# A change to a kernel

A Trainium2 kernel in raw Bass. Each change is traced through the code before it is run; then its result is given, and at the end why.

## The inputs

From the reference program:

~~~python
D_MODEL = 1024
BATCH = 1
SEQ = 256
DEPTH = 2
N_A = DEPTH // 2
N_B = DEPTH - N_A
D_FF = 2816
D_RNN = 1280
N_GATE_BLOCKS = 5
GATE_BW = D_RNN // N_GATE_BLOCKS
CONV_WIDTH = 4
LRU_C = 8.0
N_HEADS = 16
HEAD_DIM = D_MODEL // N_HEADS
DILATION_PAIRS = ((128, 1), (512, 4), (2048, 16))
N_GROUPS = len(DILATION_PAIRS)
DEEPNORM_ALPHA = float((2 * DEPTH) ** 0.25)
DEEPNORM_BETA = float((8 * DEPTH) ** -0.25)
LN_EPS = 1e-5
NEG_INF = -1e30
N_META = 16
CHUNK = 128
PAD = (-N_META) % CHUNK
RET_HEADS = 4
RET_DK = 48
RET_DV = 96
RET_QK = RET_HEADS * RET_DK
RET_W = RET_HEADS * RET_DV
POOL_WINDOWS = (2, 4, 8, 16)
POOL_GROUP = 64
POOL_W = len(POOL_WINDOWS) * POOL_GROUP
FOX_HEADS = 6
FOX_DH = 64
FOX_W = FOX_HEADS * FOX_DH
D_MIX = RET_W + POOL_W + FOX_W
IN_SPLITS = (RET_QK, RET_QK, RET_W, RET_W, POOL_W, FOX_W, FOX_W, FOX_W, FOX_HEADS)
D_IN = sum(IN_SPLITS)
D_FF_2 = -(-8 * D_MODEL // (3 * 256)) * 256
ROPE_BASE = 10000.0
NEG_INF_2 = -1e30
def setup_inputs(seed=0):
    out = dict(first_inputs(seed))
    for name, value in second_inputs(seed + 1).items():
        if name != "x":
            out[name + "_2"] = value
    return out
def setup_inputs(seed=0):
    import zlib
    import numpy as np
    out = dict(_drawn_inputs(seed))
    spreads = {}
    factors = {'rg_conv_b': 5.294,
     'rg_gate_b': 8.0,
     'ln_emb_g_2': 5.212,
     'ln_emb_b_2': 5.05,
     'ret_gn_g_2': 8.0,
     'ln1_g_2': 3.87,
     'ln1_b_2': 3.765,
     'ln2_g_2': 4.111,
     'ln2_b_2': 3.903}
    for name, (base, spread) in spreads.items():
        noise = np.random.default_rng([zlib.crc32(name.encode()), seed]).standard_normal(out[name].shape)
        drawn = base * np.exp(spread * noise) if base else spread * noise
        out[name] = __import__('jax').numpy.asarray(drawn.astype(out[name].dtype))
    for name, factor in factors.items():
        out[name] = (out[name] * factor).astype(out[name].dtype)
    return out
~~~

## The kernel

This version passes the check below. Parts that the changes do not touch are left out, as marked.

~~~python
import numpy as np
import concourse.bass as bass
from concourse import mybir
P = 128
D = 1024
KD = D // P
SEQ = 256
META = 16
TOK = SEQ + META
FF = 2816
KF = FF // P
HALF_F = KF // 2
RNN = 1280
KR = RNN // P
# ... lines 15 to 17 left out
U_BEHIND = {("u", 2): (0,), ("u", 3): (1,), ("u", 4): (2,), ("u", 5): (3,), ("u", 6): (4, 5), ("u", 7): (6,), ("u", 8): (7,),
            ("u", 9): (8,), ("gate", 3): (9,)}
RG_VECTOR = [("y", m) for m in range(1, 6)]
H_PARTS = ((0, 5), (5, 8), (8, 10))
CONV = 4
HEADS = 16
GROUPS = 3
PAIRS = HEADS // 2
HD = 64
DILATIONS = ((128, 1), (512, 4), (2048, 16))
SCORES = P + SEQ
RET_HEADS, RET_DK, RET_DV = 4, 48, 96
HALF_DK = RET_DK // 2
POOL_WINDOWS = (2, 4, 8, 16)
POOL_PAD = max(POOL_WINDOWS)
FOX_HEADS, FOX_W = 6, 384
LOGIT_ROW = RET_DV
# ... lines 35 to 40 stand in the diff
CHUNK = HALF_F * P
QT = (112, 96, 64)
QT_AT = (0, 112, 208)
KEY_COLS = tuple(TOK - a for a in QT_AT)
KEY_AT = (0, TOK, TOK + KEY_COLS[1])
KEYS_ALL = sum(KEY_COLS)
FOX_COLS = tuple(a + n for a, n in zip(QT_AT, QT))
FOX_AT = (0, FOX_COLS[0], FOX_COLS[0] + FOX_COLS[1])
FOX_SCORES = sum(FOX_COLS)
MIX_K = RET_HEADS + 2 + 3
WIN_TILES = 22
ROT0, VR0, GATE0, POOL0, FOX0 = 0, 4, 7, 11, 13
N_LN = 11
C_G, C_B = 0, N_LN * KD
C_CW = 2 * N_LN * KD
C_CB = C_CW + CONV * KR
C_GB = C_CB + KR
# ... lines 58 to 94 left out
def build(nc, x_in, meta_in, par_in, con_in, bias_in, con2_in, poolw_in, weights, out):
    fp32, fp32r = mybir.dt.float32, mybir.dt.float32r
    ALU, ACT = mybir.AluOpType, mybir.ActivationFunctionType
    AX = mybir.AxisListType
    stages = plan()
    by_name = {st.name: st for st in stages}
    first = -(-nc.sbuf_base // 32) * 32
    slab_bytes = nc.sbuf_usable_end - first - 64
    slab = nc.sbuf_tensor("slab", [P, slab_bytes // 4], fp32)
    slab.__enter__()
    cursor = [first]
    def place(name, free, dtype=fp32):
        t = nc.alloc_sbuf_tensor_at(name, [P, *free], dtype, offset=cursor[0])
        cursor[0] += -(-4 * int(np.prod(free)) // 32) * 32
        assert cursor[0] <= first + slab_bytes, name
        return t
    raw = [place(f"raw{i}", [CHUNK]) for i in range(SLOTS)]
    whi = [place(f"whi{i}", [CHUNK], fp32r) for i in range(SLOTS)]
    wlo = [place(f"wlo{i}", [CHUNK], fp32r) for i in range(SLOTS)]
    x_hi = place("x_hi", [KD, TOK], fp32r)
    x_lo = place("x_lo", [KD, TOK], fp32r)
    ax = place("ax", [KD, TOK])
    r_at = cursor[0]
    r = place("r", [KD, TOK])
    sq_at = cursor[0]
    sq = place("sq", [KD, TOK])
    hhi_at = cursor[0]
    h_hi = place("h_hi", [KF, TOK], fp32r)
    hlo_at = cursor[0]
    h_lo = place("h_lo", [KF, TOK], fp32r)
    con = place("con", [3 * P])
    ident, ones_d, ones_head = con[:, 0:P], con[:, P:2 * P], con[:, 2 * P:3 * P]
    par = place("par", [N_PAR])
# ... lines 128 to 137 stand in the diff
    prod = place("prod", [2, TOK])
    spc = place("spc", [KR])
    nspc = place("nspc", [KR])
    lser = place("lser", [5, KR])
    mix_at = cursor[0]
    uc = place("uc", [KR, SEQ])
    dec = place("dec", [KR, SEQ])
    tnh = place("tnh", [KR, SEQ])
    ybr = place("ybr", [KR, SEQ])
    cursor[0] = mix_at
    kT = place("kT", [KD, SEQ])
    v_tok = place("v_tok", [2, D])
    qT = place("qT", [2, GROUPS, SEQ])
    dist = place("dist", [GROUPS, SCORES])
    s_at = place("s_at", [2, GROUPS, SCORES])
    nmax = place("nmax", [2, 2])
# ... lines 154 to 191 left out
    psum = nc.psum_tensor("psum", [P, 8, 512], fp32)
    ps = psum.__enter__()
    sems = []
    def sem(name):
        s = nc.semaphore(name)
        sems.append(s)
        return s.__enter__()
# ... lines 199 to 204 left out
    raw_landed = [sem(f"raw_landed{i}") for i in range(SLOTS)]
    w_hi_done = sem("w_hi_done")
    w_lo_done = sem("w_lo_done")
    chunk_used = sem("chunk_used")
    acc_free = sem("acc_free")
    x_hi_done = sem("x_hi_done")
    x_ready = sem("x_ready")
    ax_done = sem("ax_done")
    gate_done = sem("gate_done")
    h_hi_done = sem("h_hi_done")
    h_ready = sem("h_ready")
    mean_done = sem("mean_done")
    shift_done = sem("shift_done")
    shifted = sem("shifted")
    ax_shifted = sem("ax_shifted")
    xc_done = sem("xc_done")
    emb_squares = sem("emb_squares")
    sums_done = sem("sums_done")
    stat_done = sem("stat_done")
    msq_done = sem("msq_done")
    sq_done = sem("sq_done")
# ... lines 226 to 232 stand in the diff
    dve_step = sem("dve_step")
    act_step = sem("act_step")
    ser_e = sem("ser_e")
    spc_done = sem("spc_done")
    u_raw = sem("u_raw")
    pad_zero = sem("pad_zero")
    conv_done = sem("conv_done")
    u_hi_done = sem("u_hi_done")
    u_ready = sem("u_ready")
    tanh_done = sem("tanh_done")
    iu_done = sem("iu_done")
    dec_done = sem("dec_done")
    a2_done = sem("a2_done")
    v_arg = sem("v_arg")
    v_root = sem("v_root")
    gelu_done = sem("gelu_done")
# ... lines 249 to 310 left out
        return *at(st, i, j + AHEAD), cols
    norms = [("out0", SEQ, "x"), ("rg_out", SEQ, "x"), ("out1", SEQ, "x"), ("out2", SEQ, "x"),
             ("o", SEQ, "x"), ("out3", SEQ, "y"), ("emb", TOK, "x"), ("mixo0", TOK, "x"),
             ("out4", TOK, "x"), ("mixo1", SEQ, "x"), ("out5", SEQ, "y")]
    norm_no = {name: n for n, (name, _, _) in enumerate(norms)}
    version, versions = {"start": 0}, 1
    for name, _, kind in norms:
        if kind == "x":
            version[name] = versions
            versions += 1
    tok0 = lambda T: TOK - T
    x_of = {}
    now = "start"
    for st in stages:
        x_of[st.name] = version[now]
        if st.name in norm_no:
# ... lines 327 to 333 stand in the diff
    acc = lambda bank, T: ps[:, bank, 0:T]
    h_base = [KF * f for f in range(6)]
    @block.sync
    def _(sp):
        def load(st, i, j, first=False):
            n, slot, _ = at(st, i, j)
            if not first:
                sp.wait_ge(w_lo_done, n - SLOTS + 1)
            sp.dma_start(raw[slot][:, 0:st.cols], weights[st.name][SLOTS * i + j]).then_inc(raw_landed[slot], 16)
        for st in stages:
            start = 0
            if st.n0 == 0:
                for j in range(SLOTS):
                    load(st, 0, j, first=True)
                    if j < 2:
                        half = slice(KD // 2 * j, KD // 2 * (j + 1))
# ... lines 350 to 380 left out
    def _(pe):
        def products(slot, tile, hi, lo, bank, T, start, stop, rows=P):
            w = slice(tile * P, (tile + 1) * P)
            nc.tensor.matmul(acc(bank, T), whi[slot][0:rows, w], hi, start=start, stop=False)
            nc.tensor.matmul(acc(bank, T), whi[slot][0:rows, w], lo, start=False, stop=False)
            return nc.tensor.matmul(acc(bank, T), wlo[slot][0:rows, w], hi, start=False, stop=stop)
        def x_tile(k, T):
            return x_hi[:, k, tok0(T):TOK], x_lo[:, k, tok0(T):TOK]
        def from_x(st, i, j, bank, behind, arriving=False):
            T = tokens[st.name]
# ... lines 391 to 393 left out
            for k in range(KD):
                if arriving:
                    pe.wait_ge(x_ready, k + 1)
                last = products(slot, k, *x_tile(k, T), bank, T, k == 0, k == KD - 1)
            last.then_inc(chunk_used, 1)
        def first_chunks(st):
            T = tokens[st.name]
# ... lines 401 to 417 left out
        def from_h(st, i, j, tiles, ready=None, begun=None):
            first = isinstance(i, int) and i == 0
            todo = [k for k in range(tiles) if not (begun and first and j < 2 and k in begun)]
# ... lines 421 to 423 left out
            for n, k in enumerate(todo):
                if ready and j == 0 and first:
# ... lines 426 to 429 left out
        def h_products(st, i, j, k, start, stop):
            T = tokens[st.name]
# ... lines 432 to 439 left out
        def keep_warm(count):
            for _ in range(count):
                nc.tensor.matmul(acc(7, SEQ), h_hi[:, 0, 0:P], h_hi[:, 0, 0:SEQ], start=True, stop=True)
        def shift(st, i, j):
            if isinstance(i, int) and i == 0 and j == (2 if st.chunks == 2 * KD else 1):
                T = tokens[st.name]
                pe.wait_ge(inputs_in, 32)
                pe.wait_ge(acc_free, st.u0 + 1)
                nc.tensor.matmul(acc(7, T), ones_d, r[:, 0, tok0(T):TOK], start=True, stop=True).then_inc(shift_done, 1)
        def ffn(f):
            st = by_name[f"in{f}"]
            all_from_x(st, lambda i, j: 2 * i + (st.u0 + j // 2 - 1))
            so = by_name[f"out{f}"]
            T = tokens[so.name]
            def half(i, j):
                n, slot, _ = at(so, i, j)
                if j % 2 == 0:
                    pe.wait_ge(acc_free, 2 * i + (so.u0 + j // 2 - 1))
                pe.wait_ge(w_lo_done, n + 1)
                for t in range(HALF_F):
                    k = (j % 2) * HALF_F + t
                    if t == 0 or k >= KF - 2:
                        pe.wait_ge(h_ready, h_base[f] + (HALF_F if k == 0 else KF - 2 if t == 0 else k + 1))
                    last = products(slot, t, h_hi[:, k, 0:T], h_lo[:, k, 0:T], j // 2, T, k == 0, k == KF - 1)
                last.then_inc(chunk_used, 1)
                shift(so, i, j)
            steps(pe, so.chunks, half, start=1)
        def layer_norm(name):
# ... lines 468 to 509 stand in the diff
            first_chunks(st)
            dense = [s for s, (kind, _) in enumerate(RG_ORDER) if kind != "gate"]
            for s in range(FIRST, st.chunks):
                kind, b = RG_ORDER[s]
                i, j = s // SLOTS, s % SLOTS
                if kind != "gate":
                    c = dense.index(s)
                    from_x(st, i, j, c % 4, st.u0 + (dense[c - 4] + 1 if c >= 4 else 0))
                    continue
                n, slot, _ = at(st, i, j)
                pe.wait_ge(w_lo_done, n + 1)
                if b:
                    pe.wait_ge(acc_free, st.u0 + RG_ORDER.index(("gate", b - 1)) + 1)
                pe.wait_ge(u_ready, 2 * b + 2)
                for m in range(4):
                    for k in range(2):
# ... lines 526 to 533 left out
            def ready(k):
                for n, (first, _) in enumerate(H_PARTS):
                    if k == first:
                        pe.wait_ge(rg_ready, n + 1)
            steps(pe, so.chunks, lambda i, j: from_h(so, i, j, KR, ready=ready, begun=early))
        def keys_values():
# ... lines 540 to 542 left out
            for t in range(2):
                for m in range(KD):
                    last = nc.tensor.transpose(ps[:, 4 + 2 * t + m // 4, (m % 4) * P:(m % 4 + 1) * P],
                                               sq[:, m, t * P:(t + 1) * P], ident)
            last.then_inc(vT_done, 1)
        def attention():
# ... lines 549 to 556 left out
            def scores(a):
# ... lines 558 to 561 left out
                for g in range(GROUPS):
                    nc.tensor.matmul(ps[:, 2 + g, 0:P], qT[rows, hp % 2, g, 0:P], kT[rows, hp, 0:P], start=True, stop=True)
                    last = nc.tensor.matmul(ps[:, 2 + g, P:SCORES], qT[rows, hp % 2, g, P:SEQ], kT[rows, hp, :],
                                            start=True, stop=True)
                last.then_inc(scored, 1)
            def transposed(a):
# ... lines 568 to 570 left out
                for n in range(SCORES // P):
                    last = nc.tensor.transpose(ps[:, 5, n * P:(n + 1) * P], s_at[:, a % 2, 0, n * P:(n + 1) * P], ident)
                last.then_inc(pT_done, 1)
            def values(a):
                hp, e = a // 2, a % 2
                o = ps[HD * e:HD * (e + 1), 6 + hp % 2, :]
# ... lines 577 to 579 left out
                col = slice(HD * a, HD * (a + 1))
                nc.tensor.matmul(o[:, 0:SEQ], v_tok[:, 0, col], pT[:, a % 2, 0:SEQ], start=True, stop=False)
                nc.tensor.matmul(o[:, P:SEQ], v_tok[:, 1, col], pT[:, a % 2, SEQ:SEQ + P],
# ... lines 583 to 615 left out
        def hybrid(l):
# ... lines 617 to 628 left out
            def fox_scores(h):
# ... lines 630 to 639 left out
                for q, (bank, c) in enumerate(((b, 0), (b, FOX_AT[1]), (b + 1, 0))):
                    n = FOX_COLS[q]
                    o = ps[0:QT[q], bank, c:c + n]
# ... lines 643 to 646 left out
            def fox_transposed(h):
# ... lines 648 to 650 left out
                for k in range(3):
                    for q in range(k, 3):
                        to, c = KEY_AT[k] + QT_AT[q] - QT_AT[k], FOX_AT[q] + QT_AT[k]
                        last = nc.tensor.transpose(ps[0:QT[k], 4, to:to + QT[q]], s_fox[0:QT[q], b, c:c + QT[k]],
                                                   con[0:QT[q], 0:QT[q]])
                last.then_inc(pT_done, 1)
            def by_values(o, v, col, weights_t):
                for k in range(3):
                    last = nc.tensor.matmul(o[:, QT_AT[k]:TOK], v[0:QT[k], k, col],
                                            weights_t[0:QT[k], KEY_AT[k]:KEY_AT[k] + KEY_COLS[k]], start=k == 0, stop=k == 2)
                return last
            def fox_values(h):
                o = ps[HD * (h % 2):HD * (h % 2 + 1), 5, :]
# ... lines 664 to 666 left out
            def transposes(src, tiles, dst_bank):
                for t in range(3):
                    for m in range(tiles):
                        last = nc.tensor.transpose(ps[0:QT[t], dst_bank[t][0], dst_bank[t][1] + m * P:dst_bank[t][1] + (m + 1) * P],
                                                   src[:, m, token_tiles(t)], ident)
# ... lines 672 to 674 left out
            def ret_scores(h):
# ... lines 676 to 681 left out
                for k in range(3):
                    o = ps[0:QT[k], 2 + h % 2, KEY_AT[k]:KEY_AT[k] + KEY_COLS[k]]
# ... lines 684 to 687 left out
            def ret_values(h):
# ... lines 689 to 692 left out
                o = ps[0:RET_DV, out_bank[h], :]
                by_values(o, vr_tok, slice(RET_DV * h, RET_DV * (h + 1)), s_fox[:, h % 2, 0:KEYS_ALL]).then_inc(ret_o, 1)
            def ret_means(h):
                pe.wait_ge(ret_osb, RET_HEADS * l + h + 1)
                nc.tensor.matmul(ps[0:RET_DV, out_bank[h], 0:TOK], ones_head[0:RET_DV, 0:RET_DV], osb[0:RET_DV, h, :],
                                 start=True, stop=True).then_inc(ret_mean, 1)
            def ret_variance(h):
                pe.wait_ge(ret_sq, RET_HEADS * l + h + 1)
                heads = con2[0:RET_DV, B_HEAD + RET_HEADS * h:B_HEAD + RET_HEADS * (h + 1)]
                nc.tensor.matmul(ps[0:RET_HEADS, 2, 0:TOK], heads, sqh[0:RET_DV, h % 2, :],
                                 start=h == 0, stop=h == RET_HEADS - 1).then_inc(ret_var, 1)
            def ret_spread(h):
                pe.wait_ge(ret_rstd, l + 1)
                nc.tensor.matmul(ps[0:RET_DV, out_bank[h], 0:TOK], con2[0:RET_HEADS, B_EXP + h * P:B_EXP + h * P + RET_DV],
                                 std4[0:RET_HEADS, :], start=True, stop=True).then_inc(ret_bc, 1)
            def pool_products():
                pe.wait_ge(pool_done, l + 1)
                pe.wait_ge(ret_std, l + 1)
                for m in range(2):
                    last = nc.tensor.matmul(acc(2 + m, TOK), poolw[:, l, m, :], w_b[:, m, POOL_PAD:], start=True, stop=True)
# ... lines 713 to 760 left out
        for _ in range(8):
            nc.tensor.matmul(acc(7, SEQ), sums[:, 0, 0:P], sums[:, 0, 0:SEQ], start=True, stop=True)
# ... lines 763 to 775 left out
        layer_norm("emb")
# ... lines 777 to 782 left out
    def _(act):
        own = [0]
        def link(ins):
            own[0] += 1
            ins.then_inc(act_step, 1)
# ... lines 788 to 797 left out
        def round_ahead(st, i, j, count=1):
            if st.name in behind_norm and isinstance(i, int) and i == 0:
# ... lines 800 to 802 left out
                for k in range((0, 0, 2, 5)[j], (0, 2, 5, KD)[j]):
                    nc.scalar.activation(ax[:, k, t], r[:, k, t], ACT.Identity, scale=ALPHA,
                                         bias=ab[:, KD * n + k:KD * n + k + 1]).then_inc(ax_done, 1)
# ... lines 806 to 808 left out
        def before_norm(st):
            nc.scalar.activation(spare[:, :], eps[:, :], ACT.Sqrt)
# ... lines 811 to 826 left out
        def ffn(f):
            st = by_name[f"in{f}"]
            T = tokens[st.name]
            def step(i, j):
# ... lines 831 to 833 left out
                if j % 2 == 0:
# ... lines 835 to 837 left out
                    nc.scalar.activation(sgate[:, j // 2, 0:T], acc(j, T), ACT.Silu).then_inc(gate_done, 1)
# ... lines 839 to 847 left out
        def square(st, i, j):
            T = tokens[st.name]
            t = slice(tok0(T), TOK)
            if isinstance(i, int) and i + j == 0:
                return
            if isinstance(i, int) and i + j == 1:
                act.wait_ge(shifted, norm_stages.index(st.name) + 1)
                nc.scalar.activation(sq[:, 0, t], r[:, 0, t], ACT.Square).then_inc(sq_done, 1)
            act.wait_ge(acc_free, i + (st.u0 + j + 1))
            nc.scalar.activation(sq[:, i + j, t], r[:, i + j, t], ACT.Square).then_inc(sq_done, 1)
        def squares(st):
            def step(i, j):
                m = SLOTS * i + j
                round_ahead(st, i, j)
                if m == st.chunks - 1:
                    before_norm(st)
                if m:
                    square(st, 0, m - 1)
            steps(act, st.chunks, step)
            square(st, 0, st.chunks - 1)
        def layer_norm(name):
# ... lines 869 to 887 stand in the diff
            b = lambda k: par[:, C_B + KD * n + k:C_B + KD * n + k + 1]
            for k in range(KD):
                act.wait_ge(xn_done, KD * n + k + 1)
                if kind == "x":
                    nc.scalar.activation(x_hi[:, k, t], r[:, k, t], ACT.Identity, bias=b(k)).then_inc(x_hi_done, 1)
                else:
                    nc.scalar.activation(r[:, k, t], r[:, k, t], ACT.Identity, bias=b(k)).then_inc(y_done, 1)
            last_norm[:] = n, t
        def recurrent():
            st = by_name["rg"]
            col = lambda c, k: par[:, c + k:c + k + 1]
            def round_u(m):
                act.wait_ge(conv_done, m + 1)
                nc.scalar.activation(h_hi[:, KR + m, 0:SEQ], uc[:, m, :], ACT.Copy).then_inc(u_hi_done, 1)
            def tanh(m):
                nc.scalar.activation(tnh[:, m, :], dec[:, m, :], ACT.Tanh, scale=spc[:, m:m + 1]).then_inc(tanh_done, 1)
# ... lines 904 to 906 left out
            def decay_squared(half):
# ... lines 908 to 910 left out
                nc.scalar.activation(a2[:, :, :], dec[:, 5 * half:5 * half + 5, :], ACT.Square).then_inc(a2_done, 1)
            def root(half):
                c = slice(5 * half, 5 * half + 5)
                act.wait_ge(v_arg, half + 1)
                nc.scalar.activation(tnh[:, c, :], tnh[:, c, :], ACT.Sqrt).then_inc(v_root, 1)
            def gelu(part):
                first, end = H_PARTS[part]
                act.wait_ge(acc_free, st.u0 + RG_ORDER.index(("y", end - 1)) + 1)
                nc.scalar.activation(ybr[:, first:end, :], ybr[:, first:end, :], ACT.Gelu_apprx_tanh).then_inc(gelu_done, 1)
            def round_result(part):
                first, end = H_PARTS[part]
                act.wait_ge(rg_prod, part + 1)
                nc.scalar.activation(h_hi[:, first:end, 0:SEQ], dec[:, first:end, :], ACT.Copy).then_inc(rg_hi, 1)
            act.wait_ge(pad_zero, 1)
            for s, (kind, m) in enumerate(RG_ORDER):
# ... lines 926 to 949 left out
                if kind == "u":
                    bank = acc((m % 4), SEQ)
                    if m >= 2:
                        act.wait_ge(conv_done, m - 1)
                    nc.scalar.activation(upad[:, m % 2, CONV - 1:], bank, ACT.Copy).then_inc(u_raw, 1)
                    nc.scalar.activation(uc[:, m, :], bank, ACT.Identity, scale=col(C_CW, (CONV - 1) * KR + m),
                                         bias=col(C_CB, m)).then_inc(acc_free, 1)
                elif kind == "gate":
                    for d in range(2):
                        nc.scalar.activation(dec[:, 2 * m + d, :], acc(4 + d, SEQ), ACT.Sigmoid, bias=col(C_GB, 2 * m + d))
                    for d in range(2):
                        last = nc.scalar.activation(ybr[:, 2 * m + d, :], acc(6 + d, SEQ), ACT.Sigmoid,
                                                    bias=col(C_GB, KR + 2 * m + d))
                    last.then_inc(acc_free, 1)
                else:
                    act.wait_ge(iu_done, m // 2 + 1)
                    nc.scalar.activation(ybr[:, m, :], acc((KR + m) % 4, SEQ), ACT.Copy).then_inc(acc_free, 1)
# ... lines 967 to 970 left out
        def keys_values():
            st = by_name["kv"]
            for s in range(2 * KD):
                round_ahead(st, s // SLOTS, s % SLOTS)
                act.wait_ge(chunk_used, st.n0 + s + 1)
                dst = kT[:, s, :] if s < KD else sq[:, s - KD, 0:SEQ]
                nc.scalar.activation(dst, acc(s % SLOTS, SEQ), ACT.Copy).then_inc(acc_free, 1)
            act.wait_ge(vT_done, 1)
            for t in range(2):
                for half in range(2):
                    nc.scalar.activation(v_tok[:, t, 512 * half:512 * half + 512], ps[:, 4 + 2 * t + half, :],
                                         ACT.Copy).then_inc(v_copied, 1)
        def attention():
            st = by_name["q"]
            def query(s):
# ... lines 986 to 990 left out
                nc.scalar.activation(qT[:, hp % 2, s % GROUPS, :], acc(two_banks(s), SEQ), ACT.Copy,
                                     scale=float(HD) ** -0.5).then_inc(acc_free, 1)
            def exps(a):
                act.wait_ge(nmax_done, a + 1)
                b = a % 2
                nc.scalar.activation(s_at[:, b, :, 0:P], s_at[:, b, :, 0:P], ACT.Exp,
                                     bias=nmax[:, b, 0:1], accum_out=den[:, b, 0:1])
                nc.scalar.activation(s_at[:, b, :, P:], s_at[:, b, :, P:], ACT.Exp,
                                     bias=nmax[:, b, 1:2], accum_out=den[:, b, 1:2]).then_inc(probs, 1)
            def copy_transposed(a):
# ... lines 1001 to 1003 left out
                nc.scalar.activation(pT[:, a % 2, :], ps[:, 5, 0:SCORES], ACT.Copy).then_inc(pT_copied, 1)
            def round_output(hp):
                act.wait_ge(pv_done, 2 * hp + 2)
                nc.scalar.activation(h_hi[:, hp, 0:SEQ], acc(6 + hp % 2, SEQ), ACT.Copy).then_inc(at_hi, 1)
# ... lines 1008 to 1026 left out
        def hybrid(l):
# ... lines 1028 to 1030 left out
            def tile(s):
                src = acc(two_banks(s), TOK)
# ... lines 1033 to 1037 left out
                elif s < POOL0:
                    if s == GATE0:
                        bf = par[lr, C_BF + l:C_BF + l + 1]
                        nc.scalar.activation(sgate[lr, 0, :], ps[lr, two_banks(s), 0:TOK], ACT.Identity, bias=bf).then_inc(fx_done, 1)
                        link(nc.scalar.activation(sgate[lr, 1, :], ps[lr, two_banks(s), 0:TOK], ACT.Abs, bias=bf))
# ... lines 1043 to 1055 left out
            def exps(h):
                act.wait_ge(nmax_done, HEADS + f0 + h + 1)
                b = h % 2
                for q, (c, n, m) in enumerate(zip(FOX_AT, FOX_COLS, QT)):
                    last = nc.scalar.activation(s_fox[0:m, b, c:c + n], s_fox[0:m, b, c:c + n], ACT.Exp,
                                                bias=nmax_f[0:m, b, q:q + 1], accum_out=den_f[0:m, b, q:q + 1])
                last.then_inc(probs, 1)
            def copy_transposed(h):
# ... lines 1064 to 1066 left out
                for k in range(3):
                    c = slice(KEY_AT[k], KEY_AT[k] + KEY_COLS[k])
                    last = nc.scalar.activation(pT_fox[0:QT[k], h % 2, c], ps[0:QT[k], 4, c], ACT.Copy)
                last.then_inc(pT_copied, 1)
            def round_output(hp):
                act.wait_ge(pv_done, HEADS + f0 + 2 * hp + 2)
                nc.scalar.activation(h_hi[:, RET_HEADS + 2 + hp, :], acc(5, TOK), ACT.Copy).then_inc(at_hi, 1)
            def copy_values(n, dst, banks):
                cols = FOX_W
                act.wait_ge(vt2_done, 2 * l + n + 1)
                for t in range(3):
                    last = nc.scalar.activation(dst[0:QT[t], t, 0:cols], ps[0:QT[t], banks[t], 0:cols], ACT.Copy)
# ... lines 1079 to 1081 left out
            for s in range(WIN_TILES):
# ... lines 1083 to 1087 left out
                if 3 <= n < 3 + RET_HEADS:
                    h = n - 3
                    act.wait_ge(ret_o, RET_HEADS * l + h + 1)
                    nc.scalar.activation(osb[hd, h, :], ps[hd, out_bank[h], 0:TOK], ACT.Copy).then_inc(ret_osb, 1)
                if 5 <= n < 5 + RET_HEADS:
# ... lines 1093 to 1096 left out
                    nc.scalar.activation(sqh[hd, h % 2, :], osb[hd, h, :], ACT.Square).then_inc(ret_sq, 1)
# ... lines 1098 to 1100 left out
                if n == 9:
                    act.wait_ge(ret_var, RET_HEADS * (l + 1))
                    nc.scalar.activation(std4[0:RET_HEADS, :], ps[0:RET_HEADS, 2, 0:TOK], ACT.Sqrt,
                                         bias=eps[0:RET_HEADS, 0:1]).then_inc(ret_std, 1)
                if n == 12:
                    act.wait_ge(pool_mm, l + 1)
                    for m in range(2):
                        nc.scalar.activation(h_hi[:, RET_HEADS + m, :], acc(2 + m, TOK), ACT.Copy,
# ... lines 1109 to 1133 left out
        layer_norm("emb")
# ... lines 1135 to 1140 left out
    def _(dve):
        own = [0]
        def link(ins):
            own[0] += 1
            ins.then_inc(dve_step, 1)
            dve.wait_ge(dve_step, own[0])
        V = nc.vector
        f = lambda ap: ap.bitcast(fp32)
        def rest_of_chunk(n, slot, rnd, cols):
            dve.wait_ge(w_hi_done, n + 1)
            V.tensor_tensor(wlo[slot][:, 0:cols], raw[slot][:, 0:cols], f(whi[slot][:, 0:cols]),
                            ALU.subtract).then_inc(w_lo_done, 1)
# ... lines 1153 to 1160 left out
        def log1p(part, e, s, s2, p):
            if part == 0:
                link(V.tensor_scalar(s, e, 2.0, None, ALU.add))
                link(V.reciprocal(s, s))
            elif part == 1:
                link(V.tensor_tensor(s, s, e, ALU.mult))
                link(V.tensor_tensor(s2, s, s, ALU.mult))
                link(V.tensor_scalar(p, s2, 1.0 / 17, None, ALU.mult))
            else:
                for odd in ((15, 13), (11, 9), (7, 5), (3,))[part - 2]:
                    link(V.scalar_tensor_tensor(p, p, 1.0 / odd, s2, ALU.add, ALU.mult))
        def start():
            V.memset(sums[:, :, :], 0.0).then_inc(zeros, 1)
            link(V.memset(eps[:, :], LN_EPS))
            dve.sem_inc(acc_free, SLOTS)
            rest_of_chunk(0, 0, 0, stages[0].cols)
            for k in range(KD):
                dve.wait_ge(x_hi_done, k + 1)
                V.tensor_tensor(x_lo[:, k, META:TOK], r[:, k, META:TOK], f(x_hi[:, k, META:TOK]),
                                ALU.subtract).then_inc(x_ready, 1)
                if k == 1:
                    rest_of_chunk(1, 1, 0, stages[0].cols)
        def parameters(part):
# ... lines 1184 to 1187 left out
            if part == 3:
                link(V.scalar_tensor_tensor(s, p, 1.0, s, ALU.add, ALU.mult))
                link(V.tensor_scalar(s2, par[:, C_LAM:C_LAM + KR], -1.0, 0.0, ALU.mult, ALU.max))
                link(V.scalar_tensor_tensor(s, s, 2.0, s2, ALU.mult, ALU.add))
                link(V.tensor_scalar(nspc[:, :], s, -8.0, None, ALU.mult))
                V.tensor_scalar(spc[:, :], s, 8.0, None, ALU.mult).then_inc(spc_done, 1)
        def ffn(fn):
            st = by_name[f"in{fn}"]
            T = tokens[st.name]
            h0 = h_base[fn]
            def step(i, j):
# ... lines 1199 to 1201 left out
                if j % 2:
# ... lines 1203 to 1206 left out
                    V.tensor_tensor(prod[:, b, 0:T], sgate[:, b, 0:T], acc(j, T), ALU.mult).then_inc(acc_free, 1)
# ... lines 1208 to 1210 left out
                    V.tensor_tensor(h_lo[:, p, 0:T], prod[:, b, 0:T], f(h_hi[:, p, 0:T]),
                                    ALU.subtract).then_inc(h_ready, 1)
# ... lines 1213 to 1220 left out
        def new_sums(st):
            dve.wait_ge(ax_done, KD * (x_of[st.name] + 1))
            link(V.memset(sums[:, :, :], 0.0))
        def add_tile(st, i, j, bank, chunks_used, scale):
            T = tokens[st.name]
            t = slice(tok0(T), TOK)
            m = i + j
            first = isinstance(i, int) and m == 0
            last = isinstance(i, int) and m == KD - 1
            def less_shift(tile, signal):
                return V.scalar_tensor_tensor(tile, acc(7, T), float(-KD), tile, ALU.mult, ALU.add).then_inc(signal, 1)
            def add_square(late):
                dve.wait_ge(sq_done, i + (KD * norm_no[st.name] + j - late + 1))
                return V.tensor_tensor(sums[:, 1, t], sums[:, 1, t], sq[:, i + (j - late), t], ALU.add)
            if isinstance(i, int) and m == 1:
                dve.wait_ge(shift_done, norm_stages.index(st.name) + 1)
                less_shift(r[:, 0, t], shifted)
                dve.wait_ge(shifted, norm_stages.index(st.name) + 1)
                V.tensor_tensor(sums[:, 0, t], sums[:, 0, t], r[:, 0, t], ALU.add)
            if not first:
                less_shift(ax[:, m, t], ax_shifted)
                dve.wait_ge(ax_shifted, i + ((KD - 1) * norm_stages.index(st.name) + j))
# ... lines 1243 to 1245 left out
            elif not first and not (isinstance(i, int) and m == 1):
                add_square(2)
            if last and st.next:
                rest_of_chunk(*ahead(st.next, 0, 0))
            dve.wait_ge(chunk_used, chunks_used)
            V.scalar_tensor_tensor(r[:, m, t], acc(bank, T), scale, ax[:, m, t], ALU.mult, ALU.add).then_inc(acc_free, 1)
            if not first and not last:
                dve.wait_ge(acc_free, i + (st.u0 + j + 1))
                V.tensor_tensor(sums[:, 0, t], sums[:, 0, t], r[:, m, t], ALU.add)
        def add_to_ax(st):
            new_sums(st)
            def step(i, j):
                rest_ahead(st, i, j)
                add_tile(st, SLOTS * i, j, j, SLOTS * i + (st.n0 + j + 1), 1.0)
            steps(dve, st.chunks, step)
        def layer_norm(name):
# ... lines 1262 to 1268 stand in the diff
            dve.wait_ge(mean_done, n + 1)
            if name == "emb":
                for k in range(0, KD, 2):
                    centre(k)
                for k in range(2, KD, 2):
                    dve.wait_ge(sq_done, KD * n + k + 2)
                    link(V.tensor_tensor(sq[:, 0:2, :], sq[:, 0:2, :], sq[:, k:k + 2, :], ALU.add))
                V.tensor_tensor(sums[:, 1, :], sq[:, 0, :], sq[:, 1, :], ALU.add).then_inc(emb_squares, 1)
            else:
# ... lines 1278 to 1300 stand in the diff
                    V.scalar_tensor_tensor(x_lo[:, k - 1, t], r[:, k - 1, t], par[:, c:c + 1], f(x_hi[:, k - 1, t]),
                                           ALU.add, ALU.subtract).then_inc(x_ready, 1)
            if name != "out3":
                nxt = by_name["out3" if name == "emb" else name].next
                if nxt:
                    rest_of_chunk(*ahead(nxt, 0, 1))
        def recurrent():
            st = by_name["rg"]
            V.memset(upad[:, :, 0:CONV - 1], 0.0).then_inc(pad_zero, 1)
            def rest_of_u(m):
                dve.wait_ge(u_hi_done, m + 1)
                V.tensor_tensor(h_lo[:, KR + m, 0:SEQ], uc[:, m, :], f(h_hi[:, KR + m, 0:SEQ]), ALU.subtract).then_inc(u_ready, 1)
            def convolve(m):
                dve.wait_ge(u_raw, m + 1)
                dve.wait_ge(acc_free, st.u0 + RG_ORDER.index(("u", m)) + 1)
                for j in range(CONV - 1):
                    ins = V.scalar_tensor_tensor(uc[:, m, :], upad[:, m % 2, j:j + SEQ],
                                                 par[:, C_CW + j * KR + m:C_CW + j * KR + m + 1], uc[:, m, :], ALU.mult, ALU.add)
                    if j < CONV - 2:
                        link(ins)
                ins.then_inc(conv_done, 1)
            def gate_input(b):
                dve.wait_ge(acc_free, st.u0 + RG_ORDER.index(("gate", b)) + 1)
                c = slice(2 * b, 2 * b + 2)
                V.tensor_tensor(uc[:, c, :], uc[:, c, :], ybr[:, c, :], ALU.mult).then_inc(iu_done, 1)
            def root_argument(half):
                c = slice(5 * half, 5 * half + 5)
                dve.wait_ge(a2_done, half + 1)
                V.scalar_tensor_tensor(tnh[:, c, :], a2[:, :, :], 1.0, tnh[:, c, :], ALU.add, ALU.mult).then_inc(v_arg, 1)
            def scan(half):
                c = slice(5 * half, 5 * half + 5)
                dve.wait_ge(v_root, half + 1)
                link(V.tensor_tensor(uc[:, c, :], uc[:, c, :], tnh[:, c, :], ALU.mult))
                for m in range(5 * half, 5 * half + 5):
                    V.tensor_tensor_scan(tnh[:, m, :], dec[:, m, :], uc[:, m, :], 0.0, ALU.mult, ALU.add).then_inc(dve_step, 1)
                    own[0] += 1
            def product(part):
# ... lines 1338 to 1340 left out
                V.tensor_tensor(dec[:, c, :], tnh[:, c, :], ybr[:, c, :], ALU.mult).then_inc(rg_prod, 1)
            def rest_of_result(part):
                first, end = H_PARTS[part]
                dve.wait_ge(rg_hi, part + 1)
                V.tensor_tensor(h_lo[:, first:end, 0:SEQ], dec[:, first:end, :], f(h_hi[:, first:end, 0:SEQ]),
                                ALU.subtract).then_inc(rg_ready, 1)
            for s, (kind, m) in enumerate(RG_ORDER):
                if (kind, m) in RG_VECTOR:
# ... lines 1349 to 1352 left out
                    V.tensor_tensor(wlo[slot][:, 0:cols], raw[slot][:, 0:cols], f(whi[slot][:, 0:cols]),
                                    ALU.subtract).then_inc(w_lo_done, 1)
# ... lines 1355 to 1381 left out
        def attention():
# ... lines 1383 to 1385 left out
            def bias_max(a):
# ... lines 1387 to 1391 left out
                V.scalar_tensor_tensor(s_at[:, b, :, :], dist[:, :, :], slope, ps[:, 2:2 + GROUPS, 0:SCORES],
                                       ALU.mult, ALU.add).then_inc(biased, 1)
# ... lines 1394 to 1396 left out
            def sum_groups(a):
                b = a % 2
                dve.wait_ge(probs, a + 1)
                V.reciprocal(rden[:, b, :], den[:, b, :])
# ... lines 1401 to 1403 left out
                V.tensor_scalar(s_at[:, b, 0, 0:P], s_at[:, b, 0, 0:P], rden[:, b, 0:1], None, ALU.mult)
                V.tensor_scalar(s_at[:, b, 0, P:], s_at[:, b, 0, P:], rden[:, b, 1:2], None, ALU.mult).then_inc(probs_ready, 1)
            def rest_of_output(hp):
                dve.wait_ge(at_hi, hp + 1)
                V.tensor_tensor(h_lo[:, hp, 0:SEQ], acc(6 + hp % 2, SEQ), f(h_hi[:, hp, 0:SEQ]), ALU.subtract).then_inc(at_ready, 1)
# ... lines 1409 to 1427 left out
        def hybrid(l):
# ... lines 1429 to 1434 left out
            def cumulative_logits(part):
# ... lines 1436 to 1441 left out
                link(V.scalar_tensor_tensor(s, p, 1.0, s, ALU.add, ALU.mult))
                link(V.tensor_scalar(s2, sgate[lr, 0, :], 0.0, None, ALU.min))
                link(V.scalar_tensor_tensor(s, s, -2.0, s2, ALU.mult, ALU.add))
                V.tensor_tensor_scan(frow[lr, 1, :], con2[lr, B_ONE:B_ONE + TOK], s, 0.0, ALU.mult, ALU.add).then_inc(c_done, 1)
            def mask_max(h):
                b = h % 2
                n_all = HEADS + f0 + h
                bank = 2 if b == 0 else 6
# ... lines 1450 to 1452 left out
                for q, at in enumerate(((bank, 0), (bank, FOX_AT[1]), (bank + 1, 0))):
                    c, n, m = FOX_AT[q], FOX_COLS[q], QT[q]
                    ins = V.tensor_tensor(s_fox[0:m, b, c:c + n], ps[0:m, at[0], at[1]:at[1] + n],
                                          con2[0:m, B_MASK + c:B_MASK + c + n], ALU.add)
                ins.then_inc(biased, 1)
                dve.wait_ge(biased, n_all + 1)
                for q, (c, n, m) in enumerate(zip(FOX_AT, FOX_COLS, QT)):
                    ins = V.tensor_reduce(nmax_f[0:m, b, q:q + 1], s_fox[0:m, b, c:c + n], AX.X, ALU.max, negate=True)
                ins.then_inc(nmax_done, 1)
            def normalise(h):
                b = h % 2
                dve.wait_ge(probs, HEADS + f0 + h + 1)
                for q in range(3):
                    ins = V.reciprocal(rden_f[0:QT[q], b, q:q + 1], den_f[0:QT[q], b, q:q + 1])
                link(ins)
                for q, (c, n, m) in enumerate(zip(FOX_AT, FOX_COLS, QT)):
                    s = s_fox[0:m, b, c:c + n]
                    ins = V.tensor_scalar(s, s, rden_f[0:m, b, q:q + 1], None, ALU.mult)
                ins.then_inc(probs_ready, 1)
            def rest_of_output(hp):
                dve.wait_ge(at_hi, PAIRS + 3 * l + hp + 1)
                k = RET_HEADS + 2 + hp
                V.tensor_tensor(h_lo[:, k, :], acc(5, TOK), f(h_hi[:, k, :]), ALU.subtract).then_inc(at_ready, 1)
            def rotate(which):
# ... lines 1477 to 1479 left out
                for half, (p, q, op) in enumerate(((cos, sin, ALU.subtract), (sin, cos, ALU.add))):
                    V.tensor_tensor(rtmp[:, 0, :], x1, p, ALU.mult)
                    link(V.tensor_tensor(rtmp[:, 1, :], x2, q, ALU.mult))
                    ins = V.tensor_tensor(rot[:, 2 * which + half, :], rtmp[:, 0, :], rtmp[:, 1, :], op)
                    ins.then_inc(rot_done, 1)
                    dve.wait_ge(rot_done, 4 * l + 2 * which + half + 1)
            def pool(part):
# ... lines 1487 to 1490 left out
                if part == 1:
                    cnt = con2[:, B_CNT:B_CNT + 2 * TOK].rearrange("p (m t) -> p m t", m=2)
                    link(V.tensor_tensor(w_b[:, :, tok], w_b[:, :, tok], cnt, ALU.mult))
                    V.tensor_tensor(w_b[:, :, tok], w_b[:, :, tok], up[:, :, tok], ALU.subtract).then_inc(pool_done, 1)
# ... lines 1495 to 1504 left out
            def decay(h):
# ... lines 1506 to 1510 left out
                for k in range(3):
                    at = slice(KEY_AT[k], KEY_AT[k] + KEY_COLS[k])
                    ins = V.tensor_tensor(s_fox[0:QT[k], h % 2, at], ps[0:QT[k], 2 + h % 2, at],
                                          k2(c, KEYS_ALL)[0:QT[k], at], ALU.mult)
                ins.then_inc(ret_d, 1)
            out_bank = (4, 5, 6, 7)
            hd = slice(0, RET_DV)
            def centre(h):
                dve.wait_ge(ret_mean, RET_HEADS * l + h + 1)
                V.tensor_tensor(osb[hd, h, :], osb[hd, h, :], ps[hd, out_bank[h], 0:TOK], ALU.subtract).then_inc(ret_xc, 1)
            def gated(h):
# ... lines 1522 to 1525 left out
                link(V.scalar_tensor_tensor(osb[hd, h, :], osb[hd, h, :], par[hd, c:c + 1], ps[hd, out_bank[h], 0:TOK], ALU.mult, ALU.mult))
                link(V.tensor_tensor(osb[hd, h, :], osb[hd, h, :], gsb[hd, h, :], ALU.mult))
                V.tensor_copy(h_hi[hd, h, :], osb[hd, h, :]).then_inc(ret_hi, 1)
                dve.wait_ge(ret_hi, n + 1)
                V.tensor_tensor(h_lo[hd, h, :], osb[hd, h, :], f(h_hi[hd, h, :]), ALU.subtract).then_inc(ret_ready, 1)
            for s in range(WIN_TILES):
# ... lines 1532 to 1542 left out
                if 4 <= n < 4 + RET_HEADS:
                    centre(n - 4)
                if n in (8, 9):
                    pool(n - 8)
                if n == 10:
                    dve.wait_ge(ret_std, l + 1)
                    V.reciprocal(std4[0:RET_HEADS, :], std4[0:RET_HEADS, :]).then_inc(ret_rstd, 1)
                if n == 12:
                    for m in range(2):
                        dve.wait_ge(pool_hi, 2 * l + m + 1)
                        V.scalar_tensor_tensor(h_lo[:, RET_HEADS + m, :], acc(2 + m, TOK),
                                               par[:, C_PS + 2 * l + m:C_PS + 2 * l + m + 1], f(h_hi[:, RET_HEADS + m, :]),
                                               ALU.mult, ALU.subtract).then_inc(pool_ready, 1)
# ... lines 1556 to 1578 left out
        layer_norm("emb")
# ... lines 1580 to 1589 left out
def constants():
# ... lines 1591 to 1597 left out
    bias = np.full((P, GROUPS, SCORES), far, np.float32)
    for g, (window, dilation) in enumerate(DILATIONS):
        seen = (dist >= 0) & (dist <= window) & (dist % dilation == 0)
        b = np.where(seen, -dist, far)
        bias[:, g, :P] = b[:P, :P]
        bias[:, g, P:] = b[P:]
# ... lines 1604 to 1627 left out
    for n, w in enumerate(POOL_WINDOWS):
        rows = slice(64 * (n % 2), 64 * (n % 2) + 64)
        c2[rows, B_CNT + (n // 2) * TOK:B_CNT + (n // 2 + 1) * TOK] = 1.0 / np.minimum(np.arange(TOK) + 1, w)
    return con.reshape(P, 3 * P), bias, c2
# ... lines 1632 to 1659 left out
def kernel(**inputs):
# ... lines 1661 to 1704 left out
    con, bias, con2 = constants()
    feature_major = lambda v: np.ascontiguousarray(v.reshape(-1, KD, P).transpose(2, 1, 0))
    arrays = {"x": feature_major(a["x"][0]), "meta": feature_major(a["meta_2"]), "par": par, "con": con,
              "bias": bias, "con2": con2, "poolw": poolw}
# ... lines 1709 to 1712 left out
    build(nc, d["x"], d["meta"], d["par"], d["con"], d["bias"], d["con2"], d["poolw"],
# ... lines 1714 to 1716 left out
~~~

## The check

Each version is built for the chip and then run in the instruction-level simulator with its race detector on. The run must end, and the outputs must be finite and agree with the reference within bounds. A version can fail by a data race, a semaphore race, a deadlock, NaN or inf, wrong values, a read of memory that it has not written, or a refusal by the build. The simulator fills memory that was never written with NaN and refuses most reads of bytes that still belong to an earlier tile.

## Change 1, to the kernel above

~~~diff
--- before.py
+++ after.py
@@ -35,6 +35,8 @@
 LAYERS_2 = 2
 ALPHA = float(4.0 ** 0.25)
 LN_EPS = 1e-5
+WARM = 26
+CENTRED_AT = (2, 4)
 SLOTS = 4
 FIRST = 2
 AHEAD = 2
@@ -128,10 +130,7 @@
     ab = place("ab", [N_LN * KD])
     eps = place("eps", [1])
     sums = place("sums", [2, TOK])
-    msq = place("msq", [3])
-    var_t = place("var_t", [3])
-    std_t = place("std_t", [3])
-    rstd_t = place("rstd_t", [3])
+    rstd = sums[:, 1, :]
     spare = place("spare", [1])
     frow = place("frow", [2, TOK])
     sgate = place("sgate", [2, TOK])
@@ -226,7 +225,6 @@
     var_ready = sem("var_ready")
     std_done = sem("std_done")
     rstd_done = sem("rstd_done")
-    spread = sem("spread")
     xn_done = sem("xn_done")
     y_done = sem("y_done")
     out_landed = sem("out_landed")
@@ -327,7 +325,6 @@
             now = st.name if st.name in version else "emb"
     tokens = {st.name: SEQ if st.n0 < by_name["mix0"].n0 or st.n0 > by_name["mix1"].n0 else TOK for st in stages}
     h_at = lambda st: META if st.name == "mixo1" else 0
-    token_starts = lambda T: [tok0(T) + min(t * P, T - P) for t in range(-(-T // P))]
     two_banks = lambda s: s % 2
     norm_stages = [x[0] for x in norms if x[0] != "emb"]
     behind_norm = {a.next.name for a in stages if a.name in norm_no and a.next}
@@ -468,42 +465,26 @@
             n = norm_no[name]
             T = norms[n][1]
             t = slice(tok0(T), TOK)
-            starts = token_starts(T)
-            started = []
-            def means(tile, first=False, last=False):
-                return nc.tensor.matmul(acc(4, T), ones_d, tile[:, t], start=first, stop=last)
-            def token_means(tile, col, last=False):
-                for m, c in enumerate(starts):
-                    ins = nc.tensor.matmul(ps[:, 5, col + m:col + m + 1], tile[:, c:c + P], ones_d[:, 0:1],
-                                           start=not started, stop=last and m == len(starts) - 1, skip_group_check=True)
-                    started.append(1)
-                return ins
+            def means(bank, tile, first=False, last=False):
+                return nc.tensor.matmul(acc(bank, T), ones_d, tile[:, t], start=first, stop=last)
             if name == "emb":
                 pe.wait_ge(xc_done, 4 * n)
                 for k in range(KD):
                     pe.wait_ge(y_done, k + 1)
-                    ins = means(r[:, k, :], k == 0, k == KD - 1)
+                    ins = means(4, r[:, k, :], k == 0, k == KD - 1)
                 ins.then_inc(mean_done, 1)
                 pe.wait_ge(emb_squares, 1)
-                ins = token_means(sums[:, 1, :], 4, True)
+                ins = means(5, sums[:, 1, :], True, True)
             else:
                 pe.wait_ge(sums_done, norm_stages.index(name) + 1)
-                means(sums[:, 0, :], first=True)
-                token_means(sums[:, 0, :], 0)
-                token_means(sums[:, 1, :], 4)
+                means(4, sums[:, 0, :], first=True)
+                means(5, sums[:, 1, :], first=True)
                 pe.wait_ge(acc_free, by_name[name].u0 + by_name[name].units)
-                means(r[:, KD - 1, :], last=True).then_inc(mean_done, 1)
-                token_means(r[:, KD - 1, :], 0)
+                means(4, r[:, KD - 1, :], last=True).then_inc(mean_done, 1)
                 pe.wait_ge(sq_done, KD * (n + 1))
-                ins = token_means(sq[:, KD - 1, :], 4, True)
+                ins = means(5, sq[:, KD - 1, :], last=True)
             ins.then_inc(stat_done, 1)
-            keep_warm(6)
-            pe.wait_ge(rstd_done, n + 1)
-            for m, c in enumerate(starts):
-                ins = nc.tensor.matmul(ps[:, 6, c - starts[0]:c - starts[0] + P], rstd_t[:, m:m + 1].broadcast_to([P, P]),
-                                       ident, start=True, stop=True)
-            ins.then_inc(spread, 1)
-            keep_warm(12)
+            keep_warm(WARM)
         def recurrent():
             st, so = by_name["rg"], by_name["rg_out"]
             pe.wait_ge(acc_free, st.u0)
@@ -869,19 +850,18 @@
             n = norm_no[name]
             _, T, kind = norms[n]
             t = slice(tok0(T), TOK)
-            nt = len(token_starts(T))
             if name == "emb":
                 for k in range(KD):
                     act.wait_ge(xc_done, 4 * n + k // 2 + 1)
                     nc.scalar.activation(sq[:, k, :], r[:, k, :], ACT.Square).then_inc(sq_done, 1)
-            act.wait_ge(stat_done, n + 1)
             if name == "emb":
-                nc.scalar.activation(std_t[:, 0:nt], ps[:, 5, 4:4 + nt], ACT.Sqrt, bias=eps[:, 0:1]).then_inc(std_done, 1)
+                act.wait_ge(stat_done, n + 1)
+                nc.scalar.activation(rstd[:, t], acc(5, T), ACT.Sqrt, bias=eps[:, 0:1]).then_inc(std_done, 1)
             else:
-                ns = norm_stages.index(name)
-                nc.scalar.activation(msq[:, 0:nt], ps[:, 5, 0:nt], ACT.Square).then_inc(msq_done, 1)
-                act.wait_ge(var_ready, ns + 1)
-                nc.scalar.activation(std_t[:, 0:nt], var_t[:, 0:nt], ACT.Sqrt, bias=eps[:, 0:1]).then_inc(std_done, 1)
+                act.wait_ge(mean_done, n + 1)
+                nc.scalar.activation(rstd[:, t], acc(4, T), ACT.Square).then_inc(msq_done, 1)
+                act.wait_ge(var_ready, norm_stages.index(name) + 1)
+                nc.scalar.activation(rstd[:, t], rstd[:, t], ACT.Sqrt, bias=eps[:, 0:1]).then_inc(std_done, 1)
             nxt = None if name == "out3" else by_name["out3" if name == "emb" else name].next
             if nxt:
                 round_chunk(*ahead(nxt, 0, 1))
@@ -1262,7 +1242,6 @@
             n = norm_no[name]
             _, T, kind = norms[n]
             t = slice(tok0(T), TOK)
-            nt = len(token_starts(T))
             def centre(k):
                 mean = acc(4, T).unsqueeze(1).broadcast_to([P, 2, T])
                 V.tensor_tensor(r[:, k:k + 2, t], r[:, k:k + 2, t], mean, ALU.subtract).then_inc(xc_done, 1)
@@ -1278,23 +1257,22 @@
                 centre(0)
                 ns = norm_stages.index(name)
                 dve.wait_ge(msq_done, ns + 1)
-                V.tensor_tensor(var_t[:, 0:nt], ps[:, 5, 4:4 + nt], msq[:, 0:nt], ALU.subtract).then_inc(var_ready, 1)
+                dve.wait_ge(stat_done, n + 1)
+                V.tensor_tensor(rstd[:, t], acc(5, T), rstd[:, t], ALU.subtract).then_inc(var_ready, 1)
+                centre(2)
             dve.wait_ge(std_done, n + 1)
-            V.reciprocal(rstd_t[:, 0:nt], std_t[:, 0:nt]).then_inc(rstd_done, 1)
-            if name != "emb":
-                centre(2)
-                centre(4)
-            dve.wait_ge(spread, n + 1)
-            dve.wait_ge(xc_done, 4 * n + 3)
+            V.reciprocal(rstd[:, t], rstd[:, t]).then_inc(rstd_done, 1)
+            dve.wait_ge(rstd_done, n + 1)
+            dve.wait_ge(xc_done, 4 * n + 2)
             v = version.get(name, 0)
             for k in range(KD + 1):
-                if k == 2 and name != "emb":
-                    centre(6)
-                if k == 6:
-                    dve.wait_ge(xc_done, 4 * n + 4)
+                if name != "emb" and k in CENTRED_AT:
+                    centre(4 + 2 * CENTRED_AT.index(k))
+                if k in (4, 6):
+                    dve.wait_ge(xc_done, 4 * n + k // 2 + 1)
                 if k < KD:
                     V.scalar_tensor_tensor(r[:, k, t], r[:, k, t], par[:, C_G + KD * n + k:C_G + KD * n + k + 1],
-                                           acc(6, T), ALU.mult, ALU.mult).then_inc(xn_done, 1)
+                                           rstd[:, t], ALU.mult, ALU.mult).then_inc(xn_done, 1)
                 if k and kind == "x":
                     c = C_B + KD * n + k - 1
                     dve.wait_ge(x_hi_done, KD * v + k)
~~~

### Trace

1. Hunks, in order.
 - Constants `WARM = 26` and `CENTRED_AT = (2, 4)` appear.
 - `msq`, `var_t`, `std_t`, `rstd_t` go; `rstd = sums[:, 1, :]` aliases the second half of `sums`.
 - Semaphore `spread` goes.
 - `token_starts` goes.
 - PE `layer_norm`: `means` takes a bank; bank 5 gets full-width mean squares; bank 6 is no longer written; one `keep_warm(WARM)` into bank 7.
 - ACT `layer_norm`: `Square` of bank 4 into `rstd` after `mean_done`; `Sqrt` in place in `rstd`.
 - DVE `layer_norm`: `nt` goes.
 - DVE `layer_norm`: variance, reciprocal and scaling all use `rstd`; `centre(2)`, `centre(4)`, `centre(6)` move; the `xc_done` thresholds change.

2. Names and space. `rstd` is defined on the line after `sums`, as a [P, 272] view. `rstd[:, t]` slices a view, as `o[:, 0:SEQ]` does on a slice of `ps`. Four 3-float tensors disappear, so less of the slab is used. The printed uses of `spread`, `token_starts` and `rstd_t` are all on removed lines. `std4` is another tensor.

3. PE banks and groups. For a non-emb norm the order is: bank 4 starts with `sums[:, 0]`; bank 5 starts with `sums[:, 1]`; bank 4 closes with `r[:, 7]` and increments `mean_done`; bank 5 closes with `sq[:, 7]` and increments `stat_done`. Does one group's start flag clear the other's bits? The Trainium skill (PSUM) limits the clear to one bank, and these groups have separate banks. T is at most 272 fp32, which fits a bank of 512. For emb, eight `r` tiles go to bank 4, and bank 5 gets one matmul with start and stop both true. Each group has one start and one stop.

4. Values. With the mean matrix `ones_d`, bank 4 holds the mean on every partition, and bank 5 the mean square. The printed `add_square` calls and the closing matmul put the last square in separately, as the removed `token_means` calls did. ACT writes mean² and DVE forms `acc(5, T) - rstd`, then ACT takes the root with eps and DVE inverts it. All operands are [P, T], with t = 16:272 when T = 256 and 0:272 when T = 272. The row is already on every partition, so the removed spread through `ident` is unnecessary. For emb the centred squares sit in `sums[:, 1, :]`, all 272 columns, and bank 5 is the variance directly. The arithmetic agrees.

5. Does ACT overwrite `sums[:, 1]` while PE still reads it? PE reads it in `means(5, sums[:, 1, :], first=True)`, before the matmul that increments `mean_done`. The skill's TensorE page says MATMULs start and complete in program order. ACT does `act.wait_ge(mean_done, n + 1)` first, so the read is over. The earlier DVE additions reach PE through `sums_done`, which already covered both halves for the old `token_means`. In emb, ACT waits `stat_done`, incremented by the very matmul that reads the buffer. This closes.

6. In-place chain on `rstd`, non-emb. ACT Square increments `msq_done`; DVE waits it and `stat_done`, subtracts, increments `var_ready`; ACT waits that, Sqrt increments `std_done`; DVE waits, `reciprocal` increments `rstd_done`; DVE waits that before scaling. Every handover has its wait, including the DVE-to-DVE one. Subtract has one PSUM input (bank 5) and one SBUF input. The scaling takes `r` and `rstd` from SBUF, both starting at partition 0, with `par` as pointer scalar. Legal.

7. Reuse of `sums`. `new_sums` memsets both halves on DVE in the next accumulating stage. The last readers of `rstd` are DVE scalings; the last one increments `xn_done`, on which ACT must act before `x_hi_done` lets DVE finish trip k = 8 for an x norm. For out3 (y) the emb norm follows, and its writes to `sums[:, 1]` come only after `mean_done`, which needs the `y_done` tiles, which need all `xn_done`. Ordered.

8. `xc_done` by hand, base 4n. Non-emb: `centre(0)` and `centre(2)` are issued, then the wait for 4n+2 covers tiles 0 to 3. At k = 2 `centre(4)` is issued. At k = 4 `centre(6)` is issued, then the wait for 4n+3 covers tiles 4 and 5. At k = 6 the wait for 4n+4 covers 6 and 7. Can `centre(6)` meet the 4n+3 wait in place of `centre(4)`? Both are on VectorE, whose queue is strict FIFO by the skill. Tile k = 8 only does the last `x_lo`. For emb all four are issued earlier, so the same waits hold. Four increments per norm keep the next base right.

9. Can `centre` damage a tile someone still reads? `centre(2)` now follows `stat_done`, which follows the square of tile 7, ACT's last. PE's `r[:, 7]` read precedes `mean_done`, and `centre(6)` comes much later. `centre(0)` keeps its place.

10. Bank 4 is read until `centre(6)`, now at k = 4, after `x_ready` of tiles 0 to 2. Could PE start the next stage into bank 4? The printed stages that follow use banks `c % 4`, `j` or `two_banks(s)`, below 4. `first_chunks` is left out in part; but in the passing code `centre(6)` likewise came after tile 0's `x_ready`, so a first product into bank 4 would already collide. Closed as far as the printed lines show.

11. Does ACT's Square of bank 4 collide with DVE's `centre(0)`? Both wait only on `mean_done` at n+1, and both read `acc(4, T)` on all quadrants. Before, ACT read bank 5. The skill's PSUM page says two engines reading one bank × quadrant can raise `PSUM_COLLISION`, reads included. So on silicon this is a real hazard. In the check, neither access changes bytes that the other reads: an ordinary race between accesses needs a write. Whether the simulator's detector also treats read with read as a bank conflict is not settled by the printed lines. This remains open, the one serious risk.

12. Other bank overlaps: while ACT and DVE read bank 4, PE finishes bank 5. DVE and ACT touch bank 5 only after `stat_done`. `keep_warm` writes bank 7, whose last reader, `less_shift(ax[:, 7])`, precedes the `acc_free` that PE waits for. It reads `h_hi[:, 0]`, as before; the former last twelve also ran with no completion signal. No new exposure shows.

13. Deadlock: PE no longer waits on `rstd_done`, nor DVE on `spread`. The cycle PE → ACT → DVE → ACT → DVE has each producer ahead of its waiter. ACT's last square is issued before its `layer_norm`, so `stat_done` can arrive while ACT waits on `var_ready`. No cycle.

14. Weighing: values, counts, aliasing and order all close. The riskiest new access is ACT's write to `rstd` over `sums[:, 1]`, closed by `act.wait_ge(mean_done, n + 1)` with in-order matmuls. The sole open point is the unordered pair of reads of bank 4; if the detector counts it, the failure is B at the first norm. Since both are reads, a pass is the likelier forecast.

Verdict before the run: it passes the check (chance of passing: 75 in 100).

### Result

The version failed with a data race.

~~~text
PsumBankConflict: PSUM bank conflict (core 0): Activation READ(psum) and the earlier DVE READ(psum) both use PSUM bank 4, partitions 0-31, and nothing orders them: the earlier instruction is DVE instruction #188 and engine Activation is only synchronized with DVE instructions through #187.
Prior Instruction I-13811 : DVE TensorTensor wait:S[mean_done]>=1 out=[dt.float32@r_64_set+16:[[2176, 128], [272, 2], [1, 256]]] in=[dt.float32@r_64_set+16:[[2176, 128], [272, 2], [1, 256]], dt.float32@psum_set+2048:[[4096, 128], [0, 2], [1, 256]]] op=AluOpType.subtract  update:S[xc_done]++1
Current Instruction I-11072 : ACT Activation wait:S[mean_done]>=1 out=[dt.float32@sums_72_set+288:[[544, 128], [1, 256]]] in=[dt.float32@psum_set+2048:[[4096, 128], [1, 256]], 0, 1, 0] func=ActivationFunctionType.Square  update:S[msq_done]++1
~~~

## Trying a fix

Step 11 found this as its open point: in bank 4, DVE #188 is `centre(0)`, the prior instruction, and `Square` is the current one; both wait only `mean_done` >= 1. A repair must order the reads; issuing `centre(0)` after the existing `msq_done` wait needs no new wait.

~~~diff
--- before.py
+++ after.py
@@ -1255,7 +1255,7 @@
                 V.tensor_tensor(sums[:, 1, :], sq[:, 0, :], sq[:, 1, :], ALU.add).then_inc(emb_squares, 1)
             else:
-                centre(0)
                 ns = norm_stages.index(name)
                 dve.wait_ge(msq_done, ns + 1)
+                centre(0)
                 dve.wait_ge(stat_done, n + 1)
                 V.tensor_tensor(rstd[:, t], acc(5, T), rstd[:, t], ALU.subtract).then_inc(var_ready, 1)
~~~

ACT's `Square` needs only `mean_done`, so DVE's wait for `msq_done` cannot deadlock, and all four `centre` calls then follow ACT's read of bank 4. The `xc_done` and `msq_done` counts and the space stay the same. The emb norm has no ACT read of bank 4. The remaining risk is a later fault hidden by this first one, such as a left-out early PE write into bank 4 before `centre(6)`; a pass is likely. Chance of passing: 88 in 100.

The patched version passed the check.

The run confirms that ordering ACT's `Square` before `centre(0)` cures the fault; the patched version was not run on a chip. It adds no wait, only moving `centre(0)` behind the one for `msq_done`. It gives up the overlap of `centre(0)` with the `Square`, and keeps every line of the change. The printed code shows no second place to mend: in `layer_norm("emb")`, ACT reads bank 5 only. That a repair must order the reads is too strict: reads of separate banks, as before the change, would not conflict either.

## Why change 1 failed

The deciding rule is in the message and in the Trainium skill's PSUM page: two engines on one bank and quadrant at once collide, reads against reads included. By that page a chip would be harmed too, with error 1004 and wrong data if the reads overlap; this kernel was not run on one. Before the change, ACT squared columns of bank 5 while DVE centred from bank 4, so the banks were apart.

The trace in hindsight. Step 11 found the pair and the rule and left the point open, but leaned towards a pass: "an ordinary race between accesses needs a write". For this check that was the wrong test: the check counts unordered accesses by two engines to one PSUM bank and quadrant, reads included, and reports them as a data race. Step 14 then called the pass likelier on the ground that both are reads.

Step 10 argued from the passing code for bank 4's late readers; that is not a reason by itself, since the change moves `centre(6)` from k = 2 to k = 4. Its list of banks below 4 is also incomplete: the recurrent gates are read from `acc(4 + d, SEQ)` and `acc(6 + d, SEQ)`, and `keys_values` transposes into banks 4 to 7. The message names neither, and the patched version, with `centre(6)` still at k = 4, passed.

To carry over. When a change makes an engine access a PSUM bank and quadrant that another engine also accesses, look for waits that order the two accesses, because unordered accesses there conflict even if neither writes.
